# A change to a kernel

A Trainium2 kernel in raw Bass. Each change is traced through the code before it is run; then its result is given, and at the end why.

## The inputs

From the reference program:

~~~python
D_MODEL = 1024
BATCH = 1
SEQ = 1024
DEPTH = 1
HEAD_DIM = 64
N_HEADS_DIL = 8
N_HEADS_NA = 8
D_DIL = N_HEADS_DIL * HEAD_DIM
D_NA = N_HEADS_NA * HEAD_DIM
D_MIX = D_DIL + D_NA
DIL_PATTERNS = ((128, 1), (512, 4), (2048, 16))
DIL_BLOCK = 64
GRID_W = 64
NA_KH = 8
NA_KW = 16
NA_QCB = NA_KW
NA_KCB = 2 * NA_KW
D_FF = 2816
N_MOD = 9
DEEPNORM_ALPHA = (2.0 * DEPTH) ** 0.25
DEEPNORM_BETA = (8.0 * DEPTH) ** -0.25
LN_EPS = 1e-5
NEG_INF = -1e30
kernel_name = "hybrid_dilated_neighbourhood_macaron_encoder"
_drawn_inputs = setup_inputs
def setup_inputs(seed: int = 0) -> dict:
    key = jax.random.key(seed)
    ks = jax.random.split(key, 20)
    f32 = jnp.float32
    L, D = DEPTH, D_MODEL
    def nrm(k, shape, scale):
        return jax.random.normal(k, shape, f32) * scale
    x = nrm(ks[0], (BATCH, SEQ, D), 1.0)
    c = nrm(ks[1], (BATCH, D), 1.0)
    w_ada = nrm(ks[2], (L, D, N_MOD * D), D ** -0.5)
    b_ada = nrm(ks[3], (L, N_MOD * D), 0.02)
    ffn1_w_gate = nrm(ks[4], (L, D, D_FF), D ** -0.5 * DEEPNORM_BETA)
    ffn1_w_up = nrm(ks[5], (L, D, D_FF), D ** -0.5 * DEEPNORM_BETA)
    ffn1_w_down = nrm(ks[6], (L, D_FF, D), D_FF ** -0.5 * DEEPNORM_BETA)
    qk_a = nrm(ks[7], (L, D, 2 * D_DIL), D ** -0.5)
    v_a = nrm(ks[8], (L, D, D_DIL), D ** -0.5 * DEEPNORM_BETA)
    qk_b = nrm(ks[9], (L, D, 2 * D_NA), D ** -0.5)
    v_b = nrm(ks[10], (L, D, D_NA), D ** -0.5 * DEEPNORM_BETA)
    w_in = jnp.concatenate([qk_a, v_a, qk_b, v_b], axis=-1)
    rpb = nrm(ks[11], (L, N_HEADS_NA, 2 * NA_KH - 1, 2 * NA_KW - 1), 0.1)
    w_out = nrm(ks[12], (L, D_MIX, D), D_MIX ** -0.5 * DEEPNORM_BETA)
    ffn2_w_gate = nrm(ks[13], (L, D, D_FF), D ** -0.5 * DEEPNORM_BETA)
    ffn2_w_up = nrm(ks[14], (L, D, D_FF), D ** -0.5 * DEEPNORM_BETA)
    ffn2_w_down = nrm(ks[15], (L, D_FF, D), D_FF ** -0.5 * DEEPNORM_BETA)
    ln_g = 1.0 + nrm(ks[16], (L, 3, D), 0.02)
    ln_b = nrm(ks[17], (L, 3, D), 0.02)
    return {"x": x, "c": c, "w_ada": w_ada, "b_ada": b_ada,
            "ffn1_w_gate": ffn1_w_gate, "ffn1_w_up": ffn1_w_up, "ffn1_w_down": ffn1_w_down,
            "w_in": w_in, "rpb": rpb, "w_out": w_out,
            "ffn2_w_gate": ffn2_w_gate, "ffn2_w_up": ffn2_w_up, "ffn2_w_down": ffn2_w_down,
            "ln_g": ln_g, "ln_b": ln_b}
def setup_inputs(seed=0):
    import zlib
    import numpy as np
    out = dict(_drawn_inputs(seed))
    spreads = {}
    factors = {'b_ada': 8.0, 'rpb': 8.0}
    for name, (base, spread) in spreads.items():
        noise = np.random.default_rng([zlib.crc32(name.encode()), seed]).standard_normal(out[name].shape)
        drawn = base * np.exp(spread * noise) if base else spread * noise
        out[name] = __import__('jax').numpy.asarray(drawn.astype(out[name].dtype))
    for name, factor in factors.items():
        out[name] = (out[name] * factor).astype(out[name].dtype)
    return out
~~~

## The kernel

This version passes the check below. Parts that the changes do not touch are left out, as marked.

~~~python
from contextlib import ExitStack
import concourse.bass as bass
import concourse.mybir as mybir
import numpy as np
F32 = mybir.dt.float32
F32R = mybir.dt.float32r
ALU = mybir.AluOpType
ACT = mybir.ActivationFunctionType
AX = mybir.AxisListType
P = 128
S = 1024
D = 1024
F = 2816
N_MOD = 9
KT = D // P
TT = S // P
NB = 512
HALVES = S // NB
# ... lines 19 to 26 left out
HEADS = 8
# ... lines 28 to 55 left out
def dilated_bias():
# ... lines 57 to 62 left out
    for h, s in enumerate(slopes()):
# ... lines 64 to 81 left out
class Parts:
    def __init__(self, nc, stack):
        self.nc, self.stack = nc, stack
    def sb(self, name, shape, dt=F32):
        return self.stack.enter_context(self.nc.sbuf_tensor(name, shape, dt))
    def ps(self, name, shape, dt=F32):
        return self.stack.enter_context(self.nc.psum_tensor(name, shape, dt))
    def sem(self, name):
        return self.nc.alloc_semaphore(name=name)
def modulation_phase(nc, top, c, w_ada, b_ada, ident_in, rpb, mods, ident, cs, tab, mod_col, x, acc, nrm):
# ... lines 92 to 103 left out
    with ExitStack() as st:
# ... lines 105 to 111 left out
        raw = a.sb("m_raw", [HEADS, nr, nw])
        pad = a.sb("m_pad", [HEADS, TAB_R, TAB_W])
        sums = a.ps("m_sums", [P, 2, NB])
        turned = a.ps("m_turned_ps", [P, NB])
        block = st.enter_context(nc.Block())
        @block.sync
        def _(sp):
# ... lines 119 to 124 left out
            def load_x(t):
                sp.dma_start(acc[:, t, :], x[P * t:P * t + P, :]).then_inc(x_ld[t], 16)
# ... lines 127 to 140 left out
        def _(act):
            act.dma_start(ident[:, :], ident_in).then_inc(in_ld, 16)
            act.dma_start(raw[:, :, :], rpb[0]).then_inc(rpb_ld, 16)
# ... lines 144 to 151 left out
            for g in range(TT // 2):
                ln.root(act, g)
                for t in (2 * g, 2 * g + 1):
                    ln.normalise(act, nrm[:, t, :], acc[:, t, :], t)
            act.wait_ge(tab_st, 16 * QC)
        @block.tensor
        def _(pe):
# ... lines 159 to 170 left out
            nc.tensor.transpose(turned[:, 0:rows], grid[:, :], ident[0:rows, 0:rows]).then_inc(turned_s, 1)
        @block.vector
        def _(dve):
# ... lines 174 to 177 left out
            nc.vector.tensor_scalar(pad[:, r0:r0 + nr, c0:c0 + nw], raw[:, :, :], -1.0, None,
                                    ALU.mult).then_inc(neg, 1)
            def normalise(g):
                for t in (2 * g, 2 * g + 1):
                    dve.wait_ge(x_ld[t], 16)
                    ln.statistics(dve, acc[:, t, :], t)
# ... lines 184 to 201 left out
def columns_phase(nc, top, tag, first, n, mods, mod_col, ident):
# ... lines 203 to 205 left out
    with ExitStack() as st:
        a = Parts(nc, st)
        grid = a.sb(tag + "_grid", [rows, P])
        turned = a.ps(tag + "_turned", [P, NB])
# ... lines 210 to 214 left out
        def _(pe):
            pe.wait_ge(ld, 16)
            nc.tensor.transpose(turned[:, 0:rows], grid[:, :], ident[0:rows, 0:rows]).then_inc(turned_s, 1)
# ... lines 218 to 225 left out
class Normaliser:
# ... lines 227 to 238 left out
    def statistics(self, dve, of, t):
# ... lines 240 to 242 left out
        nc.vector.bn_stats(s_[:, 0:6], of[:, 0:NB])
        self.chained(dve, nc.vector.bn_stats(s_[:, 6:12], of[:, NB:D]))
# ... lines 245 to 264 left out
        self.nc.scalar.activation(to, of, ACT.Identity, bias=self.sm[:, t, 19:20],
                                  scale=self.sm[:, t, 18:19]).then_inc(self.normed, 1)
class Leaving:
    ON_POOL = 2
    def __init__(self, nc, top, a, tag, acc, rows, lng, lnb, out=None):
        self.nc, self.acc, self.rows, self.lng, self.lnb, self.out = nc, acc, rows, lng, lnb, out
# ... lines 271 to 274 left out
    def load(self, sp):
        for i, r in enumerate((self.lng, self.lnb)):
            sp.dma_start(self.rows[:, i, :], r.broadcast_to([P, D])).then_inc(self.bc_ld, 16)
    def store(self, sp):
        if self.out is None:
            return
        for t in range(TT):
# ... lines 282 to 285 left out
            sp.dma_start(self.out[P * t:P * t + P, :], self.acc[:, t, :]).then_inc(self.stored, 16)
        sp.wait_ge(self.stored, 16 * TT)
    def affine(self, pool):
        nc, acc, rows = self.nc, self.acc, self.rows
        pool.wait_ge(self.bc_ld, 32)
        for t in range(TT - 1):
            pool.wait_ge(self.ln.normed, t + 1)
            nc.gpsimd.tensor_tensor(acc[:, t, :], acc[:, t, :], rows[:, 0, :], ALU.mult).then_inc(self.gained, 1)
            if t < self.ON_POOL:
                pool.wait_ge(self.gained, t + 1)
                nc.gpsimd.tensor_tensor(acc[:, t, :], acc[:, t, :], rows[:, 1, :], ALU.add).then_inc(self.shifted_p, 1)
    def normalise(self, act):
        for g in range(TT // 2):
            self.ln.root(act, g)
            for t in (2 * g, 2 * g + 1):
                self.ln.normalise(act, self.acc[:, t, :], self.acc[:, t, :], t)
    def summed(self, dve, t):
        self.ln.statistics(dve, self.acc[:, t, :], t)
# ... lines 304 to 307 left out
        dve.wait_ge(self.bc_ld, 32)
        for t in range(self.ON_POOL, TT):
            self.shift(dve, t)
    def shift(self, dve, t):
        nc, acc = self.nc, self.acc
        if t < TT - 1:
            dve.wait_ge(self.gained, t + 1)
        else:
            dve.wait_ge(self.ln.normed, TT)
            nc.vector.tensor_tensor(acc[:, t, :], acc[:, t, :], self.rows[:, 0, :], ALU.mult).then_inc(self.gained_v, 1)
# ... lines 318 to 324 stand in the diff
    ready = nrm is not None
    tr_done, hi_done, lo_done = sem("tr"), sem("hi"), sem("lo")
    mod_done = [sem("mod_v"), sem("mod_s")]
    w_hi, w_lo = sem("w_hi"), sem("w_lo")
    G = TT // HALVES
    MB = 4
    with ExitStack() as st:
        a = Parts(nc, st)
        ln = Normaliser(nc, top, a, tag)
        if not ready:
            nrm = a.sb(tag + "_nrm", [P, TT, D])
        mod = a.sb(tag + "_mod", [P, MB, NB])
        turned = a.ps(tag + "_turned", [P, MB, NB])
        block = st.enter_context(nc.Block())
        def modulate(y, eng):
            eng.wait_ge(tr_done, y + 1)
            if y >= MB:
                eng.wait_ge(lo_done, y - MB + 1)
            m = 16 * enter + y % KT
            shift, scale = mod_col[:, m:m + 1], mod_col[:, m + 8:m + 9]
            if y % 2 == 0:
                nc.vector.tensor_scalar(mod[:, y % MB, :], turned[:, y % MB, :], scale, shift, ALU.mult,
                                        ALU.add).then_inc(mod_done[0], 1)
            else:
                nc.scalar.activation(mod[:, y % MB, :], turned[:, y % MB, :], ACT.Identity, bias=shift,
                                     scale=scale).then_inc(mod_done[1], 1)
        @block.sync
        def _(sp):
            if prefetch is not None:
                prefetch(sp)
            if store is not None:
                for t in range(TT):
                    sp.wait_ge(scaled, t + 1)
                    sp.dma_start(store[P * t:P * t + P, :], acc[:, t, :]).then_inc(stored, 16)
                sp.wait_ge(stored, 16 * TT)
            for s_, n in loaded:
                sp.wait_ge(s_, n)
        @block.gpsimd
        def _(pool):
            for t in range(TT):
                if not ready:
                    pool.wait_ge(ln.normed, t + 1)
                nc.gpsimd.tensor_scalar(acc[:, t, :], acc[:, t, :], ALPHA, 1.0, ALU.mult,
                                        ALU.mult).then_inc(scaled, 1)
                if split_first is not None and t == TT // 2 - 1:
                    raw, hi, lo = split_first
                    pool.wait_ge(w_hi, 1)
                    nc.gpsimd.tensor_tensor(lo, raw, hi.bitcast(F32), ALU.subtract).then_inc(w_lo, 1)
        @block.scalar
        def _(act):
            def high(y):
                if y % 2:
                    modulate(y, act)
                act.wait_ge(mod_done[y % 2], y // 2 + 1)
                nc.scalar.copy(ut_hi[:, y % KT, NB * (y // KT):NB * (y // KT) + NB],
                               mod[:, y % MB, :]).then_inc(hi_done, 1)
            for g in range(TT // 2):
# ... lines 382 to 385 left out
                        high(y)
                for t in (2 * g, 2 * g + 1) if not ready else ():
                    ln.normalise(act, nrm[:, t, :], acc[:, t, :], t)
                if split_first is not None and g == 1:
                    for s_, n in loaded:
                        act.wait_ge(s_, n)
                    nc.scalar.copy(split_first[1], split_first[0]).then_inc(w_hi, 1)
            for y in range(KT, 2 * KT):
                high(y)
# ... lines 395 to 400 stand in the diff
                    pe.wait_ge(mod_done[y % 2], (y - MB) // 2 + 1)
                for g in range(G):
                    last = nc.tensor.transpose(turned[:, y % MB, P * g:P * g + P],
                                               nrm[:, G * (y // KT) + g, P * (y % KT):P * (y % KT) + P],
                                               ident[:, :])
                last.then_inc(tr_done, 1)
        @block.vector
        def _(dve):
            def low(y):
                dve.wait_ge(hi_done, y + 1)
                cols = slice(NB * (y // KT), NB * (y // KT) + NB)
                nc.vector.tensor_tensor(ut_lo[:, y % KT, cols], mod[:, y % MB, :],
                                        ut_hi[:, y % KT, cols].bitcast(F32), ALU.subtract).then_inc(lo_done, 1)
            def blocks(ys):
                for y in ys:
                    if y % 2 == 0:
                        modulate(y, dve)
# ... lines 418 to 421 left out
            for g in range(TT // 2):
                for t in (2 * g, 2 * g + 1) if not ready else ():
                    ln.statistics(dve, acc[:, t, :], t)
# ... lines 425 to 427 left out
                    ln.coefficients(dve, g)
            blocks(range(KT, 2 * KT))
def ffn_views(w_gate, w_up, w_down):
    return (w_gate.rearrange("(k p) n -> p k n", p=P), w_up.rearrange("(k p) n -> p k n", p=P),
            w_down.rearrange("(f p) n -> p f n", p=P))
def ffn_prefetch(views, raw, raw_d, loaded):
    def prefetch(sp):
        gate_v, up_v, down_v = views
        sp.dma_start(raw[:, :, 0, :], gate_v[:, :, 0:2 * P]).then_inc(loaded, 16)
# ... lines 437 to 443 stand in the diff
    gu_mm, silu_done, mul_done = top.sem(tag + "_gu_mm"), top.sem(tag + "_silu"), top.sem(tag + "_mul")
    hid_hi_s, hid_lo_s = top.sem(tag + "_hid_hi"), top.sem(tag + "_hid_lo")
    d_mm, d_add = top.sem(tag + "_d_mm"), top.sem(tag + "_d_add")
    g_ld, g_half, scaled = top.sem(tag + "_g_ld"), top.sem(tag + "_g_half"), top.sem(tag + "_scaled")
    NT = TT * HALVES
    DB = 4 if ada is None else 3
    AW = 256
    if ada is not None:
        cs, w_ada, b_ada, mods = ada
        b_ld = top.sem(tag + "_b_ld")
        a_ld, a_mm, a_part = top.sem(tag + "_a_ld"), top.sem(tag + "_a_mm"), top.sem(tag + "_a_part")
        a_row, a_st = top.sem(tag + "_a_row"), top.sem(tag + "_a_st")
    gate_v, up_v, down_v = views
# ... lines 457 to 471 stand in the diff
            arow = a.sb(tag + "_arow", [33, 2, AW])
            am = a.ps(tag + "_am", [P, 2, AW])
            rows = aw[:, :, :].rearrange("p (i k) n -> p i (k n)", i=2)
        else:
            rows = a.sb(tag + "_rows", [P, 2, D])
        leaving = Leaving(nc, top, a, tag, acc, rows, lng, lnb, out)
        block = st.enter_context(nc.Block())
        @block.sync
        def _(sp):
            def load_gu(q):
                sp.wait_ge(w_lo[1], q)
                cols = bass.ds(q * 2 * P, 2 * P)
                sp.dma_start(raw[:, :, 0, :], gate_v[:, :, cols]).then_inc(ld_gu, 16)
                sp.dma_start(raw[:, :, 1, :], up_v[:, :, cols]).then_inc(ld_gu, 16)
            def load_d(q):
                sp.wait_ge(d_lo, q)
                sp.dma_start(raw_d[:, :, :], down_v[:, bass.ds(q * 2, 2), :]).then_inc(ld_d, 16)
            def load_b(r):
                if ada is not None:
                    sp.dma_start(arow[32:33, :, :].rearrange("p c n -> p (c n)"),
                                 b_ada[:, bass.ds(r * 2 * AW + M_FIRST, 2 * AW)]).then_inc(b_ld, 16)
            def store_row(r):
                if ada is not None:
# ... lines 495 to 498 left out
            if ada is None:
                sp.dma_start(gates[:, :], gate.broadcast_to([P, D])).then_inc(g_ld, 16)
            load_gu(1)
            for r in range(EARLY // 2 if ada is not None else 0):
                store_row(r)
                load_b(r + 1)
                if (r + 1) * 2 * AW == D:
                    sp.wait_ge(a_st, 16 * (r + 1))
                    sp.dma_start(gates[:, :], gate.broadcast_to([P, D])).then_inc(g_ld, 16)
# ... lines 508 to 516 left out
            if ada is not None:
# ... lines 518 to 522 left out
        def _(pool):
            def scale(q, first):
                if not first:
                    pool.wait_ge(ld_d, 16 * q)
                for i in range(2):
                    ins = nc.gpsimd.tensor_tensor(raw_d[:, i, :], raw_d[:, i, :], gates[:, :], ALU.mult)
                ins.then_inc(scaled, 1)
            def load_ada(c, first=False):
                if ada is not None:
                    if not first:
                        pool.wait_ge(a_mm, c)
                    pool.dma_start(aw[:, :, :], w_ada[:, :, bass.ds(c * AW + M_FIRST, AW)]).then_inc(a_ld, 16)
            pool.sem_inc(d_add, NT)
            for c in range(EARLY + 1):
                load_ada(c, c == 0)
            pool.wait_ge(g_ld, 16)
            nc.gpsimd.tensor_scalar(gates[:, :], gates[:, :], resid, 1.0, ALU.mult, ALU.mult).then_inc(g_half, 1)
            pool.wait_ge(g_half, 1)
            scale(0, True)
            load_ada(EARLY + 1)
            with pool.Fori(1, PAIRS) as q:
                load_ada(q * 2 + EARLY)
                scale(q, False)
                load_ada(q * 2 + (EARLY + 1))
            leaving.affine(pool)
        @block.scalar
        def _(act):
            def split_gu(q, i, first):
                if not first:
                    act.wait_ge(ld_gu, 32 * q)
                    act.wait_ge(gu_mm, 4 * q + 2 * i - 2)
                nc.scalar.copy(wh[:, i], raw[:, :, :, P * i:P * i + P]).then_inc(w_hi[i], 1)
            def split_d(q, first):
# ... lines 556 to 558 left out
                nc.scalar.copy(dh[:, :, :], raw_d[:, :, :]).then_inc(d_hi, 1)
            def silu(q, i, first):
                for half in range(2):
                    s_ = 4 * q + 2 * i + half
                    act.wait_ge(gu_mm, s_ + 1)
                    if not first:
                        act.wait_ge(mul_done, s_ - 1)
                    nc.scalar.activation(sil[:, half, :], gu[:, half, 0, :],
                                         ACT.Silu).then_inc(silu_done, 1)
            def split_hid(q, i, first):
                for half in range(2):
# ... lines 570 to 572 left out
                        act.wait_ge(d_mm, NT * q)
                    nc.scalar.copy(hid_hi[:, i, NB * half:NB * half + NB],
                                   prod[:, half, :]).then_inc(hid_hi_s, 1)
            def body(q, ahead):
                silu(q, 0, False)
                if ahead:
                    split_gu(q + 1, 0, False)
                split_hid(q, 0, False)
                split_d(q, False)
                silu(q, 1, False)
# ... lines 583 to 589 stand in the diff
            split_hid(0, 0, True)
            silu(0, 1, False)
            split_hid(0, 1, True)
            split_gu(1, 1, False)
            split_d(0, True)
            with act.Fori(1, PAIRS - 1) as q:
                body(q, True)
            body(PAIRS - 1, False)
            leaving.normalise(act)
        @block.vector
        def _(dve):
            def split_gu(q, i):
                dve.wait_ge(w_hi[i], q + 1)
                nc.vector.tensor_tensor(wl[:, i], raw[:, :, :, P * i:P * i + P], wh[:, i].bitcast(F32),
                                        ALU.subtract).then_inc(w_lo[i], 1)
            def split_d(q):
                dve.wait_ge(d_hi, q + 1)
                nc.vector.tensor_tensor(dl[:, :, :], raw_d[:, :, :], dh[:, :, :].bitcast(F32),
                                        ALU.subtract).then_inc(d_lo, 1)
            def mul(q, i, first, halves=(0, 1)):
                for half in halves:
# ... lines 611 to 614 left out
                    nc.vector.tensor_tensor(prod[:, half, :], sil[:, half, :], gu[:, half, 1, :],
                                            ALU.mult).then_inc(mul_done, 1)
            def split_hid(q, i):
                for half in range(2):
                    s_ = 4 * q + 2 * i + half
                    cols = slice(NB * half, NB * half + NB)
# ... lines 621 to 624 left out
            def add_down(q, tiles=range(TT)):
                for j in range(2 * tiles[0], 2 * tiles[-1] + 2):
                    t, half = j // 2, j % 2
                    cols = slice(NB * half, NB * half + NB)
                    dve.wait_ge(d_mm, NT * q + j + 1)
                    dve.wait_ge(d_add, NT * q + j + 1)
                    nc.vector.tensor_tensor(acc[:, t, cols], dp[:, j % DB, :], acc[:, t, cols],
                                            ALU.add).then_inc(d_add, 1)
            def modulation(r, i, first=False):
                if ada is None:
# ... lines 635 to 644 left out
            def body(q, ahead):
                mul(q, 0, False)
                add_down(q - 1)
                split_hid(q, 0)
                modulation(q + EARLY // 2, 0)
                split_d(q)
                if ahead:
                    split_gu(q + 1, 0)
                mul(q, 1, False)
                split_hid(q, 1)
# ... lines 655 to 661 stand in the diff
            modulation(0, 1, True)
            modulation(1, 0)
            mul(0, 0, True, [1])
            modulation(1, 1)
            split_gu(1, 0)
            split_hid(0, 0)
            modulation(2, 0)
            mul(0, 1, False, [0])
            modulation(2, 1)
            modulation(3, 0)
            mul(0, 1, False, [1])
            modulation(3, 1)
            split_hid(0, 1)
            split_gu(1, 1)
            split_d(0)
            with dve.Fori(1, PAIRS - 1) as q:
                body(q, True)
            body(PAIRS - 1, False)
            for t in range(TT):
                add_down(PAIRS - 1, [t])
                dve.wait_ge(d_add, NT * PAIRS + 2 * t + 2)
                leaving.summed(dve, t)
# ... lines 684 to 692 stand in the diff
                        pe.wait_ge(mul_done, s_ - 1)
                    for g in range(2):
                        for k in range(KT):
                            for n, (l, r) in enumerate(((wh, ut_hi), (wh, ut_lo), (wl, ut_hi))):
                                last = nc.tensor.matmul(gu[:, half, g, :], l[:, i, k, g, :],
                                                        r[:, k, cols], start=(k == 0 and n == 0),
                                                        stop=(k == KT - 1 and n == 2))
                        if g == 1:
                            last.then_inc(gu_mm, 1)
                        if between is not None:
                            between(2 * half + g)
            def down(q, first=False):
                pe.wait_ge(hid_lo_s, 4 * (q + 1))
                pe.wait_ge(d_lo, q + 1)
                for j in range(NT):
                    t, half = j // 2, j % 2
                    pe.wait_ge(d_add, NT * (q + 1) + max(j - DB + 1, 0))
                    for i in range(2):
                        for n, (l, r) in enumerate(((hid_hi, dh), (hid_hi, dl), (hid_lo, dh))):
                            last = nc.tensor.matmul(dp[:, j % DB, :], l[:, i, P * t:P * t + P],
                                                    r[:, i, NB * half:NB * half + NB],
                                                    start=(i == 0 and n == 0), stop=(i == 1 and n == 2))
                    last.then_inc(d_mm, 1)
            def modulate(r, i, first=False):
                if ada is None:
                    return
                pe.wait_ge(a_ld, 32 * r + 16 * i + 16)
                if not first:
                    pe.wait_ge(a_row, 2 * r + i)
                for n in range(KT // 4):
                    for j in range(4):
                        k = KT // 4 * j + n
                        last = nc.tensor.matmul(am[32 * j:32 * j + 1, i, :], cs[:, k:k + 1], aw[:, k, :],
# ... lines 726 to 732 stand in the diff
                modulate(q + EARLY // 2, 0)
                down(q - 1)
                gate_up(q, 1, False)
                modulate(q + EARLY // 2, 1)
            down(PAIRS - 1)
def band_start(t):
    return min(max(P * t - HD, 0), S - BAND)
def value_tiles_a():
    return ([(P * n, 1) for n in NAT] + [(o, 1) for o in OFFS]
            + [(CL * P * c + r, CL) for r in range(CL) for c in range(2)])
def products(dil, half):
    out = []
    if not dil:
        for cb in range(CBS // HALVES):
            for rc in range(ROWS // RC):
                users = [(cb * RBS + rb, rc - rb) for rb in range(RBS) if 0 <= rc - rb < KR // RC]
                out.append((rc * CBS + half * CBS // HALVES + cb, users, None))
        return out
    for v, (start, step) in enumerate(value_tiles_a()):
# ... lines 752 to 754 left out
        for t in range(TT // HALVES):
            w0 = band_start(half * TT // HALVES + t)
            users += [(t, ch) for ch in range(BAND // P) if w0 + P * ch == start]
        if users:
            out.append((v, users, None))
    for r in range(CL):
        for c in range(CK // P):
            out.append((len(NAT) + len(OFFS) + 2 * r + c, [(t, BAND // P + c) for t in range(TT // HALVES)], r))
    return out
def load_projections(eng, raw, w_in, at, loaded):
    w_v = w_in.rearrange("(k p) n -> p k n", p=P)
# ... lines 766 to 772 stand in the diff
    HT = TT // HALVES
    NV = A_VT if dil else (ROWS // RC) * CBS
    VB = 4
    NVG = -(-NV // VB)
    UN = 2 * HT
    NU = HALVES * UN
    NPJ = 3 * HALVES
    LAG = 3
    PROJECTED = (2, 1, 0)
    def sem(name):
        return top.sem(f"{tag}_{name}")
    w_ld, b_ld, w_hi, w_lo = sem("w_ld"), sem("b_ld"), sem("w_hi"), sem("w_lo")
    zeroed, pj_mm, pj_v, pj_s = sem("zeroed"), sem("pj_mm"), sem("pj_v"), sem("pj_s")
# ... lines 786 to 788 left out
    with ExitStack() as st:
        a = Parts(nc, st)
        raw, wh, wl = weights
# ... lines 792 to 797 left out
        y = a.sb(tag + "_y", [P, S])
        if dil:
            kc = a.sb("a_kc", [P, CL, CK])
            bias = a.sb("a_bias", [P, A_PAD])
        else:
            runs = a.sb("b_runs", [P, 2, RUN_R * TAB_W])
            mask = a.sb("b_mask", [P, RBS * 3, B_K])
            bias = a.sb("b_bias", [P, 2, RBS * 3, B_K])
            vc = a.sb("b_vc", [P, CBS, ROWS, KC])
        flat = scratch[:, :, :].rearrange("p t d -> p (t d)")
# ... lines 808 to 814 stand in the diff
        block = st.enter_context(nc.Block())
        def project(p, j, eng):
            on_vector = eng is nc.vector
            copy = nc.vector.tensor_copy if on_vector else nc.scalar.copy
            i = 0 if on_vector else 1
            for half in range(HALVES) if j == 0 else [i]:
                eng.wait_ge(pj_mm, NPJ * p + 2 * PROJECTED.index(j) + half + 1)
                if j == 0:
                    rows = slice(HD * i, HD * i + HD)
                    if dil:
                        to = q[rows, i, NB * half:NB * half + NB].rearrange("p (t r m) -> p t r m", r=CL, m=CQ)
                        of = pj[rows, half, :].rearrange("p (t m r) -> p t r m", r=CL, m=CQ)
                    else:
                        to = q[rows, i, :].rearrange("p (c b r w) -> p c b r w", c=CBS, b=RBS,
                                                     r=QR)[:, :, half]
                        of = pj[rows, half, :].rearrange("p (r c w) -> p c r w", r=QR, c=CBS)
# ... lines 831 to 834 left out
                elif j == 2 and not dil:
                    for cb in range(CBS):
                        ins = copy(vc[:, cb, QR * half:QR * half + QR, :],
                                   pj[:, half, :].rearrange("p (r c) -> p r c", c=COLS)[:, :, KC0[cb]:KC0[cb] + KC])
                else:
                    if j == 1 and dil:
                        m0 = CK // HALVES * half
                        copy(kc[:, :, m0:m0 + CK // HALVES], pj[:, half, :].rearrange("p (m r) -> p r m", r=CL))
                    ins = copy(kv[:, j - 1, NB * half:NB * half + NB], pj[:, half, :])
# ... lines 844 to 850 left out
        def _(sp):
            def pair(p, first, last):
                if not last or w_next is not None:
                    if not first:
                        sp.wait_ge(w_lo, p)
                    load_projections(sp, raw, w_in, w_next if last else (p + 1) * P + w_at, w_ld)
                if dil:
                    if not first:
                        sp.wait_ge(low, NU * p)
                    sp.dma_start(bias[:, :], bias_in[:, bass.ds(p, 1), :].rearrange("p o w -> p (o w)")
                                 ).then_inc(b_ld, 16)
                sp.wait_ge(y_out, HALVES * (p + 1))
                sp.dma_start(y_t[bass.ds(p + y_at, 1)].rearrange("o p s -> (o p) s"), y[:, :]
                             ).then_inc(y_st, 16)
            if not dil:
                sp.dma_start(mask[:, :, :], bias_in).then_inc(b_ld, 16)
            over_pairs(sp, pair)
            sp.wait_ge(y_st, 16 * HP)
        @block.gpsimd
        def _(pool):
            for i in range(2):
                nc.gpsimd.memset(q[HD * (1 - i):HD * (2 - i), i, :], 0.0).then_inc(zeroed, 1)
            if dil:
                return
            pool.wait_ge(zeroed, 2)
            for p in range(HP):
                if p >= 1:
                    pool.wait_ge(b_ready, 2 * RBS * 3 * p)
                for rr in range(QR):
                    at = (QR - 1 - rr) * TAB_W
                    pool.dma_start(runs[QC * rr:QC * rr + QC, :, 0:RUN],
                                   tab[:, 2 * p:2 * p + 2, at:at + RUN]).then_inc(r_ld, 16)
                pool.wait_ge(r_ld, 16 * QR * (p + 1))
# ... lines 884 to 897 left out
        def _(act):
            def split(p):
                act.wait_ge(w_ld, 48 * p)
                act.wait_ge(pj_mm, NPJ * p)
                nc.scalar.copy(wh[:, :, :, :], raw[:, :, :, :]).then_inc(w_hi, 1)
# ... lines 903 to 909 left out
            def turned_out(p, m, first):
                act.wait_ge(p_tr, NU * p + m + 1)
                half, n = m // UN, m % UN
                if n == 0 and not (first and half == 0):
                    act.wait_ge(pv, HALVES * p + half)
                nc.scalar.copy(pt[:, n % 2, n // 2], tr[:, n % 2, 0:W].rearrange("p (c q) -> p c q", c=NC)
                               ).then_inc(p_out, 1)
            def pair(p, first, last):
                project(p, 1, act)
                project(p, 0, act)
                for m in range(NU + LAG):
                    if m < NU:
                        exponential(p, m, first)
                    if m == UN + LAG and not (last and w_next is None):
# ... lines 924 to 931 left out
        def _(dve):
            def split(p):
                dve.wait_ge(w_hi, p)
                nc.vector.tensor_tensor(wl[:, :, :, :], raw[:, :, :, :], wh[:, :, :, :].bitcast(F32),
                                        ALU.subtract).then_inc(w_lo, 1)
# ... lines 937 to 979 left out
            def output(p, half, first):
                dve.wait_ge(pv, HALVES * p + half + 1)
                if half == 0 and not first:
                    dve.wait_ge(y_st, 16 * p)
                if dil:
                    to = y[:, NB * half:NB * half + NB].rearrange("p (t m r) -> p t r m", r=CL, m=CQ)
                    of = o[:, half, :].rearrange("p (t r m) -> p t r m", r=CL, m=CQ)
                    ins = nc.vector.tensor_copy(to, of)
                else:
                    n = CBS // HALVES
# ... lines 990 to 995 left out
            def pair(p, first, last):
# ... lines 997 to 999 left out
                for m in range(NU + 2):
                    step(p, m, first)
                    if m == UN + LAG and not (last and w_next is None):
# ... lines 1003 to 1011 left out
        def _(pe):
# ... lines 1013 to 1017 left out
            def project(p, j, half, first=False):
                x = 2 * PROJECTED.index(j) + half
                if x == 0 and not first:
                    pe.wait_ge(w_lo, p)
# ... lines 1022 to 1028 left out
                for k in range(KT):
                    for n, (l, r) in enumerate(((wh, ut_hi), (wh, ut_lo), (wl, ut_hi))):
                        last = nc.tensor.matmul(pj[:, half, :], l[:, k, j, :],
                                                r[:, k, NB * half:NB * half + NB],
                                                start=(k == 0 and n == 0), stop=(k == KT - 1 and n == 2))
                last.then_inc(pj_mm, 1)
# ... lines 1035 to 1040 left out
            def values(p, first):
# ... lines 1042 to 1044 left out
                for g in range(NVG):
                    if g >= 2:
                        pe.wait_ge(v_out, NVG * p + g - 1)
                    for v in range(VB * g, min(VB * g + VB, NV)):
                        at = P * (v - VB * g)
                        last = nc.tensor.transpose(tr[:, g % 2, at:at + P], value_source(v), ident[:, :])
# ... lines 1051 to 1071 left out
            def turn(p, m, first):
# ... lines 1073 to 1078 left out
                for c in range(NC):
                    last = nc.tensor.transpose(tr[:, b, P * c:P * c + P], pn[:, b, P * c:P * c + P],
                                               ident[:, :])
                last.then_inc(p_tr, 1)
            def multiply(p, half, first):
                pe.wait_ge(p_out, NU * p + UN * (half + 1))
                if not first:
                    pe.wait_ge(y_out, HALVES * (p - 1) + half + 1)
                todo = products(dil, half)
                for n, (v, users, cls) in enumerate(todo):
                    for i in range(2):
                        to = o[HD * i:HD * i + HD, half, :]
                        if cls is not None:
# ... lines 1092 to 1104 left out
            def pair(p, first, last):
                for half in range(HALVES):
                    project(p, 1, half)
                values(p, first)
                for half in range(HALVES):
                    project(p, 0, half)
                out_of_banks(p, NPJ)
                for m in range(NU + LAG):
                    if m < NU:
                        score(p, m, first)
                    if m >= LAG:
                        turn(p, m - LAG, first)
                    if NU - 1 <= m < NU - 1 + HALVES and not last:
                        project(p + 1, 2, m - (NU - 1))
# ... lines 1119 to 1125 stand in the diff
def output_projection_phase(nc, top, w_out, y_t, h_t, gate, ut_hi, ut_lo, acc, lng, lnb):
    y_ld = [top.sem(f"o_y_ld{b}") for b in range(2)]
    w_ld = [top.sem(f"o_w_ld{b}") for b in range(2)]
    g_ld, h_ld, scaled = top.sem("o_g_ld"), top.sem("o_h_ld"), top.sem("o_scaled")
    y_hi, y_lo, w_hi, w_lo = top.sem("o_y_hi"), top.sem("o_y_lo"), top.sem("o_w_hi"), top.sem("o_w_lo")
    mm, out = top.sem("o_mm"), top.sem("o_out")
    NT = TT * HALVES
    BANKS = 8
    with ExitStack() as st:
        a = Parts(nc, st)
# ... lines 1136 to 1138 left out
        wh = a.sb("o_wh", [P, KT, D], F32R)
        wl = a.sb("o_wl", [P, KT, D], F32R)
        ps = a.ps("o_ps", [P, BANKS, NB])
        leaving = Leaving(nc, top, a, "o", acc, a.sb("o_rows", [P, 2, D]), lng, lnb)
        block = st.enter_context(nc.Block())
        @block.sync
        def _(sp):
            for k in range(KT):
                b = k % 2
                if k >= 2:
                    sp.wait_ge(y_lo, k - 1)
                    sp.wait_ge(w_lo, k - 1)
                sp.dma_start(w[:, b, :], w_out[P * k:P * k + P, :]).then_inc(w_ld[b], 16)
                if k == 0:
                    sp.dma_start(gates[:, :], gate.broadcast_to([P, D])).then_inc(g_ld, 16)
                sp.dma_start(y[:, b, :], y_t[k]).then_inc(y_ld[b], 16)
            sp.dma_start(acc[:, :, :], h_t.rearrange("(t p) d -> p t d", p=P)).then_inc(h_ld, 16)
# ... lines 1156 to 1164 left out
        def _(act):
            for k in range(KT):
                act.wait_ge(y_ld[k % 2], 16 * (k // 2 + 1))
                nc.scalar.copy(ut_hi[:, k, :], y[:, k % 2, :]).then_inc(y_hi, 1)
                act.wait_ge(scaled, k + 1)
                nc.scalar.copy(wh[:, k, :], w[:, k % 2, :]).then_inc(w_hi, 1)
            leaving.normalise(act)
        @block.vector
        def _(dve):
            for k in range(KT):
                dve.wait_ge(y_hi, k + 1)
                nc.vector.tensor_tensor(ut_lo[:, k, :], y[:, k % 2, :], ut_hi[:, k, :].bitcast(F32),
                                        ALU.subtract).then_inc(y_lo, 1)
                dve.wait_ge(w_hi, k + 1)
                nc.vector.tensor_tensor(wl[:, k, :], w[:, k % 2, :], wh[:, k, :].bitcast(F32),
                                        ALU.subtract).then_inc(w_lo, 1)
            dve.wait_ge(h_ld, 16)
            for j in range(NT):
                cols = slice(NB * (j % 2), NB * (j % 2) + NB)
                dve.wait_ge(mm, j + 1)
                nc.vector.tensor_tensor(acc[:, j // 2, cols], ps[:, j % BANKS, :], acc[:, j // 2, cols],
# ... lines 1186 to 1192 left out
        def _(pe):
            def block_of(j, k):
                t, half = j // 2, j % 2
                for n, (l, r) in enumerate(((ut_hi, wh), (ut_hi, wl), (ut_lo, wh))):
                    last = nc.tensor.matmul(ps[:, j % BANKS, :], l[:, k, P * t:P * t + P],
                                            r[:, k, NB * half:NB * half + NB],
# ... lines 1199 to 1201 left out
            for k in range(KT):
                pe.wait_ge(w_lo, k + 1)
# ... lines 1204 to 1209 left out
def kernel_program(nc, x, c, w_ada, b_ada, g1, u1, d1, w_in, rpb, w_out, g2, u2, d2, ln_g, ln_b,
                   ident_in, a_bias, b_mask, out):
    mods = nc.dram_tensor("mods", [1, N_MOD * D], F32, kind="Internal").ap()
    h_t = nc.dram_tensor("scaled_h_before_mix", [S, D], F32, kind="Internal").ap()
    y_t = nc.dram_tensor("mixed_turned", [KT, P, S], F32, kind="Internal").ap()
    tab = nc.dram_tensor("bias_table", [QC, HEADS, TAB_R * TAB_W], F32, kind="Internal").ap()
    ada_v = w_ada.rearrange("l (k p) n -> p (l k) n", p=P)
    with ExitStack() as st:
        top = Parts(nc, st)
        mod_col = top.sb("mod_col", [P, 3 * 2 * KT])
        ident = top.sb("ident", [P, P])
        cs = top.sb("silu_c", [P, KT])
        acc = top.sb("acc", [P, TT, D])
        ut_hi = top.sb("ut_hi", [P, KT, S], F32R)
        ut_lo = top.sb("ut_lo", [P, KT, S], F32R)
# ... lines 1225 to 1235 stand in the diff
                    nrm = None
                    if start is not None:
# ... lines 1238 to 1249 stand in the diff
        with nc.cleanup_on_exit():
            columns_phase(nc, top, "c1", 1, 2, mods, mod_col, ident)
        with ExitStack() as inner:
            own = Parts(nc, inner)
            raw = own.sb("in_raw", [P, KT, 3, P])
# ... lines 1255 to 1271 stand in the diff
        ffn("f2", (g2, u2, d2), 2, None, None, out)
def kernel(x, c, w_ada, b_ada, ffn1_w_gate, ffn1_w_up, ffn1_w_down, w_in, rpb, w_out,
           ffn2_w_gate, ffn2_w_up, ffn2_w_down, ln_g, ln_b):
    import concourse.bacc as bacc
    from concourse.bass_utils import run_bass_kernel_spmd
    nc = bacc.Bacc("TRN2", target_bir_lowering=False, num_devices=1)
    arrays = dict(x=x, c=c, w_ada=w_ada, b_ada=b_ada, ffn1_w_gate=ffn1_w_gate, ffn1_w_up=ffn1_w_up,
                  ffn1_w_down=ffn1_w_down, w_in=w_in, rpb=rpb, w_out=w_out, ffn2_w_gate=ffn2_w_gate,
                  ffn2_w_up=ffn2_w_up, ffn2_w_down=ffn2_w_down, ln_g=ln_g, ln_b=ln_b)
    arrays.update(identity=np.eye(P, dtype=np.float32), dilated_bias=dilated_bias(),
# ... lines 1282 to 1286 left out
    kernel_program(nc, d["x"][0], d["c"], d["w_ada"], d["b_ada"], d["ffn1_w_gate"][0], d["ffn1_w_up"][0],
                   d["ffn1_w_down"][0], d["w_in"][0], d["rpb"], d["w_out"][0], d["ffn2_w_gate"][0],
                   d["ffn2_w_up"][0], d["ffn2_w_down"][0], d["ln_g"], d["ln_b"], d["identity"],
# ... lines 1290 to 1292 left out
~~~

## The check

Each version is built for the chip and then run in the instruction-level simulator with its race detector on. The run must end, and the outputs must be finite and agree with the reference within bounds. A version can fail by a data race, a semaphore race, a deadlock, NaN or inf, wrong values, a read of memory that it has not written, or a refusal by the build. The simulator fills memory that was never written with NaN and refuses most reads of bytes that still belong to an earlier tile.

## Change 1, to the kernel above

~~~diff
--- before.py
+++ after.py
@@ -318,7 +318,7 @@
             dve.wait_ge(self.gained_v, 1)
         nc.vector.tensor_tensor(acc[:, t, :], acc[:, t, :], self.rows[:, 1, :], ALU.add).then_inc(self.shifted_v, 1)
 def boundary_phase(nc, top, tag, acc, mod_col, ident, ut_hi, ut_lo, enter, nrm=None, store=None, prefetch=None,
-                   loaded=(), split_first=None):
+                   loaded=(), split_first=None, begin=None):
     def sem(name):
         return top.sem(f"{tag}_{name}")
     stored, scaled = sem("stored"), sem("scaled")
@@ -395,6 +395,14 @@
         @block.tensor
         def _(pe):
             for y in range(2 * KT):
+                if begin is not None and y >= KT:
+                    if y == KT:
+                        pe.wait_ge(lo_done, KT)
+                        pe.wait_ge(w_lo, 1)
+                        begin(0)
+                        begin(1)
+                    if y < 2 * KT - 2:
+                        begin(y - KT + 2)
                 if not ready:
                     pe.wait_ge(ln.normed, G * (y // KT + 1))
                 if y >= MB:
@@ -437,7 +445,10 @@
         sp.dma_start(raw[:, :, 1, :], up_v[:, :, 0:2 * P]).then_inc(loaded, 16)
         sp.dma_start(raw_d[:, :, :], down_v[:, 0:2, :]).then_inc(loaded, 16)
     return prefetch
-def ffn_phase(nc, top, tag, views, raw, raw_d, gate, resid, ut_hi, ut_lo, acc, ada, lng, lnb, out):
+def ffn_weights(a, tag):
+    return a.sb(tag + "_wh", [P, 2, KT, 2, P], F32R), a.sb(tag + "_wl", [P, 2, KT, 2, P], F32R)
+def ffn_phase(nc, top, tag, views, raw, raw_d, gate, resid, ut_hi, ut_lo, acc, ada, lng, lnb, out, gu,
+              begun=None):
     ld_gu, ld_d = top.sem(tag + "_ld_gu"), top.sem(tag + "_ld_d")
     w_hi, w_lo = [top.sem(f"{tag}_w_hi{i}") for i in range(2)], [top.sem(f"{tag}_w_lo{i}") for i in range(2)]
     d_hi, d_lo = top.sem(tag + "_d_hi"), top.sem(tag + "_d_lo")
@@ -457,15 +468,16 @@
     with ExitStack() as st:
         a = Parts(nc, st)
         gates = a.sb(tag + "_gates", [P, D])
-        wh = a.sb(tag + "_wh", [P, 2, KT, 2, P], F32R)
-        wl = a.sb(tag + "_wl", [P, 2, KT, 2, P], F32R)
+        if begun is not None:
+            wh, wl = begun
+        else:
+            wh, wl = ffn_weights(a, tag)
         dh = a.sb(tag + "_dh", [P, 2, D], F32R)
         dl = a.sb(tag + "_dl", [P, 2, D], F32R)
         hid_hi = a.sb(tag + "_hidh", [P, 2, S], F32R)
         hid_lo = a.sb(tag + "_hidl", [P, 2, S], F32R)
         sil = a.sb(tag + "_sil", [P, 2, NB])
         prod = a.sb(tag + "_prod", [P, 2, NB])
-        gu = a.ps(tag + "_gu", [P, 2, 2, NB])
         dp = a.ps(tag + "_dp", [P, DB, NB])
         if ada is not None:
             aw = a.sb(tag + "_aw", [P, KT, AW])
@@ -583,7 +595,9 @@
                 split_hid(q, 1, False)
                 if ahead:
                     split_gu(q + 1, 1, False)
-            for i in range(2):
+            if begun is not None:
+                act.sem_inc(w_hi[0], 1)
+            for i in range(2) if begun is None else [1]:
                 split_gu(0, i, True)
             silu(0, 0, True)
             split_gu(1, 0, False)
@@ -655,7 +669,9 @@
                 if ahead:
                     split_gu(q + 1, 1)
                 modulation(q + EARLY // 2, 1)
-            for i in range(2):
+            if begun is not None:
+                dve.sem_inc(w_lo[0], 1)
+            for i in range(2) if begun is None else [1]:
                 split_gu(0, i)
             modulation(0, 0, True)
             mul(0, 0, True, [0])
@@ -684,9 +700,9 @@
             leaving.finish(dve)
         @block.tensor
         def _(pe):
-            def gate_up(q, i, first, between=None):
+            def gate_up(q, i, first, between=None, halves=(0, 1)):
                 pe.wait_ge(w_lo[i], q + 1)
-                for half in range(2):
+                for half in halves:
                     s_ = 4 * q + 2 * i + half
                     cols = slice(NB * half, NB * half + NB)
                     if not first:
@@ -726,7 +742,9 @@
                                                 start=(n == 0), stop=(n == KT // 4 - 1),
                                                 skip_group_check=True)
                 last.then_inc(a_mm, 1)
-            gate_up(0, 0, True, lambda n: modulate(n // 2, n % 2, n == 0))
+            if begun is not None:
+                pe.sem_inc(gu_mm, 1)
+            gate_up(0, 0, True, lambda n: modulate(n // 2, n % 2, n == 0), (0, 1) if begun is None else (1,))
             gate_up(0, 1, False, lambda n: modulate(2 + n // 2, n % 2))
             with pe.Fori(1, PAIRS) as q:
                 gate_up(q, 0, False)
@@ -766,7 +784,7 @@
     for j in range(3):
         eng.dma_start(raw[:, :, j, :], w_v[:, :, bass.ds(at + j * D // 2, P)]).then_inc(loaded, 16)
 def attention_phase(nc, top, tag, w_in, w_at, w_next, y_at, ut_hi, ut_lo, scratch, ident, bias_in, tab, y_t,
-                    weights):
+                    weights, pj, begun):
     dil = tag == "a"
     NC = 4 if dil else 3
     W = NC * P
@@ -808,7 +826,6 @@
         pt_flat = flat[:, 0:2 * HT * W].rearrange("p (h x) -> p h x", h=2)
         pt = pt_flat.rearrange("p h (t c q) -> p h t c q", t=HT, c=NC)
         vt = flat[:, TT * D // 2:TT * D // 2 + NV * P].rearrange("p (v f) -> p v f", v=NV)
-        pj = a.ps(tag + "_pj", [P, 2, NB])
         sc = a.ps(tag + "_sc", [P, 2, NB])
         tr = a.ps(tag + "_tr", [P, 2, NB])
         o = a.ps(tag + "_o", [P, 2, NB])
@@ -1119,7 +1136,9 @@
                     if m - LAG == UN:
                         multiply(p, 0, first)
                 multiply(p, 1, first)
-            for half in range(HALVES):
+            if begun:
+                pe.sem_inc(pj_mm, 1)
+            for half in [1] if begun else range(HALVES):
                 project(0, 2, half, True)
             pe.wait_ge(zeroed, 2)
             over_pairs(pe, pair)
@@ -1225,11 +1244,21 @@
         common = (acc, mod_col, ident, ut_hi, ut_lo)
         def gate(j):
             return mods[:, (3 * j + 2) * D:(3 * j + 3) * D]
+        def first_products(k, wh, wl, gu):
+            for g in range(2):
+                for n, (l, r) in enumerate(((wh, ut_hi), (wh, ut_lo), (wl, ut_hi))):
+                    nc.tensor.matmul(gu[:, 0, g, :], l[:, 0, k, g, :], r[:, k, 0:NB], start=(k == 0 and n == 0),
+                                     stop=(k == KT - 1 and n == 2))
+        def first_values(k, wh, wl, pj):
+            for n, (l, r) in enumerate(((wh, ut_hi), (wh, ut_lo), (wl, ut_hi))):
+                nc.tensor.matmul(pj[:, 0, :], l[:, k, 2, :], r[:, k, 0:NB], start=(k == 0 and n == 0),
+                                 stop=(k == KT - 1 and n == 2))
         def ffn(tag, weights, j, ada, start, out):
             views = ffn_views(*weights)
             with ExitStack() as inner:
                 own = Parts(nc, inner)
                 first = top.sem(tag + "_first")
+                gu = own.ps(tag + "_gu", [P, 2, 2, NB])
                 raw = own.sb(tag + "_raw", [P, KT, 2, 2 * P])
                 raw_d = own.sb(tag + "_raw_d", [P, 2, D])
                 with ExitStack() as beginning:
@@ -1238,12 +1267,19 @@
                         nrm = Parts(nc, beginning).sb(tag + "_nrm", [P, TT, D])
                         with nc.cleanup_on_exit():
                             start(nrm)
+                    ahead, begun = {}, None
+                    if start is None:
+                        begun = wh, wl = ffn_weights(own, tag)
+                        ahead = dict(split_first=(raw[:, :, :, 0:P], wh[:, 0], wl[:, 0]),
+                                     begin=lambda k: first_products(k, wh, wl, gu))
                     with nc.cleanup_on_exit():
                         boundary_phase(nc, top, tag + "b", *common, enter=j, nrm=nrm,
-                                       prefetch=ffn_prefetch(views, raw, raw_d, first), loaded=[(first, 48)])
+                                       prefetch=ffn_prefetch(views, raw, raw_d, first), loaded=[(first, 48)],
+                                       **ahead)
                 with nc.cleanup_on_exit():
                     ffn_phase(nc, top, tag, views, raw, raw_d, gate(j), 0.5, ut_hi, ut_lo, acc, ada,
-                              lng=ln_g[0, j:j + 1, :], lnb=ln_b[0, j:j + 1, :], out=out)
+                              lng=ln_g[0, j:j + 1, :], lnb=ln_b[0, j:j + 1, :], out=out, gu=gu,
+                              begun=begun)
         ffn("f1", (g1, u1, d1), 0, (cs, ada_v, b_ada, mods),
             lambda nrm: modulation_phase(nc, top, c, ada_v, b_ada, ident_in, rpb, mods, ident, cs, tab, mod_col, x,
                                          acc, nrm), None)
@@ -1255,17 +1291,20 @@
             wh = own.sb("in_wh", [P, KT, 3, P], F32R)
             wl = own.sb("in_wl", [P, KT, 3, P], F32R)
             weights = tuple(x_[:, :, :, :] for x_ in (raw, wh, wl))
+            pj = own.ps("in_pj", [P, 2, NB])
             first = top.sem("in_first")
             at_b = 3 * D // 2
             with nc.cleanup_on_exit():
                 boundary_phase(nc, top, "b1", *common, enter=1, store=h_t,
                                prefetch=lambda sp: load_projections(sp, raw, w_in, 0, first),
-                               loaded=[(first, 48)], split_first=weights)
+                               loaded=[(first, 48)], split_first=weights,
+                               begin=lambda k: first_values(k, wh, wl, pj))
             with nc.cleanup_on_exit():
-                attention_phase(nc, top, "a", w_in, 0, at_b, 0, ut_hi, ut_lo, acc, ident, a_bias, None, y_t, weights)
+                attention_phase(nc, top, "a", w_in, 0, at_b, 0, ut_hi, ut_lo, acc, ident, a_bias, None, y_t, weights,
+                                pj, True)
             with nc.cleanup_on_exit():
                 attention_phase(nc, top, "b", w_in, at_b, None, HP, ut_hi, ut_lo, acc, ident, b_mask, tab, y_t,
-                                weights)
+                                weights, pj, False)
         with nc.cleanup_on_exit():
             output_projection_phase(nc, top, w_out, y_t, h_t, gate(1), ut_hi, ut_lo, acc,
                                     lng=ln_g[0, 1:2, :], lnb=ln_b[0, 1:2, :])
~~~

### Trace

1. The diff in order.
- `boundary_phase` gains `begin=None`. Its tensor block gains a wait on `lo_done` and `w_lo` at `y == KT`, plus the `begin(k)` calls.
- `ffn_weights` is factored out. `ffn_phase` takes `gu` and `begun`, and no longer allocates `gu` itself.
- Act, DVE and PE in `ffn_phase` replace the first split and the first half product by `sem_inc` on `w_hi[0]`, `w_lo[0]` and `gu_mm`.
- `gate_up` gains `halves`.
- `attention_phase` takes `pj` and `begun`. Its PE block does `sem_inc(pj_mm, 1)` and then only half 1.
- `kernel_program` adds `first_products` and `first_values`, allocates `gu` and `pj` outside the phases, and passes `split_first` and `begin`.

2. Are the PSUM banks enough? A bank holds 512 fp32 and there are eight.
- f1: `gu` [P,2,2,512] takes 4. With modulation's `sums` 2 and `turned` 1 that is 7 on the printed lines. With the boundary's `turned` (MB=4) it is 8. In the FFN with ada, `dp` 3 and `am` (2 x 256 fp32 = one bank) make 8.
- f2: 4+4 in the boundary; 4+4 (DB=4) in the FFN.
- Attention: `pj` 2 in the boundary with 4 makes 6; then 2+2+2+2 = 8.

All fit. Columns c1 precedes `pj`.

3. Does SBUF hold `wh` and `wl` of f2 alongside the boundary? Each is 2·8·2·128·4 = 16 KiB, so 32 KiB. The top tensors are 96 KiB (`acc`, `ut_hi`, `ut_lo`) and under 1 KiB of small ones. `raw` 16, `raw_d` 8, `nrm` 32 and `mod` 8 bring the sum to 192 KiB plus small statistics, against about 208 usable. In `ffn_phase` the two tensors only change owner, so its total stays. With `start` None nothing sits on `beginning` when `own` allocates, so the stack order holds too.

4. Names. `begun = wh, wl = ffn_weights(own, tag)` binds the pair to `begun` and unpacks it. The lambda reads `wh`, `wl`, `gu` of that call. For f1 `ahead` is empty and `begun` is None, so every old path is taken. The operands of `split_first` in f2 are `raw[:, :, :, 0:P]`, `wh[:, 0]`, `wl[:, 0]`, each [P,8,2,128], the same views that `split_gu` uses with i=0. Pool does the subtraction, all in SBUF, which is legal since none of it is PSUM.

5. Who writes `wh[:,0]` and `wl[:,0]` in f2 before they are read? Act at `g == 1` waits on `loaded` (48 from three DMAs of 16), copies and increments `w_hi`. Pool at t=3 does `pool.wait_ge(w_hi, 1)`, subtracts and increments `w_lo`. PE does `pe.wait_ge(w_lo, 1)`. The chain covers the DMA, `wh` and `wl`. Pool's wait needs normed 4 first, and act normalises t=2,3 before the copy, so there is no cycle.

6. Are the activations there? `first_products(k)` reads `r[:, k, 0:NB]` of both `ut_hi` and `ut_lo`, which are blocks y=0..7. `lo_done` rises once per `low(y)`, and each `low(y)` first waits `hi_done` for y+1. So `lo_done >= 8` covers both tensors for k=0..7. Later blocks y=8..15 write columns 512..1023, disjoint from the reads.

7. Can `pe.wait_ge(lo_done, KT)` deadlock? PE stands before transpose 8 and has issued transposes 0..7. Those need `ln.normed` 4 and `mod_done` of y-4. `modulate(7)` needs `lo_done` 4. Nothing in blocks 0..7 needs transpose 8. The question is whether DVE issues `low(7)` before `modulate(8)`, which waits `tr_done` 9. `blocks(range(KT, 2 * KT))` is a separate call at the end, so the first eight belong to an earlier call; the place of `low` in `blocks` and that call are among the left-out lines. If `low` lagged across the two calls it would hang. The printed lines give no such lag, and this remains the one unseen dependency. On act, `for y in range(KT, 2 * KT): high(y)` is also separate, and `high(7)` falls before it in the loop whose head is left out.

8. Coverage of k. At y=8: `begin(0)`, `begin(1)`, then `begin(2)`. At y=9: `begin(3)`. At y=11: `begin(5)`. At y=13: `begin(7)`. y=14 and 15 fail `y < 14`. Each k runs once and in order, start at k=0,n=0 and stop at k=7,n=2.

9. Does interleaving with transposes hurt the accumulation? The Trainium skill's PSUM page says a first matmul clears written bits over its own bank and quadrants only. `gu[:,0,0]`, `gu[:,0,1]`, `pj[:,0]` and each `turned` slot are whole separate banks. So the open groups keep their bits, and transposes into `turned` never clear them. Act and DVE read `turned` banks only, so no bank is shared with a running product. The product order of k and n matches `gate_up` and `project`, so the values are the same.

10. Is the result complete when read? The last `begin(7)` precedes the transposes of y=13..15 on PE, and the skill's TensorE page states that matmuls complete in program order. `modulate(15)` waits for `tr_done` 16, so the products have finished before that phase's last work.

11. Semaphore counts in f2.
- `gu_mm`: PE `sem_inc` gives 1, half 1 of `gate_up(0,0)` gives 2. Act `silu(0,0)` waits 1 then 2. `split_gu(1,0)` waits 4+0-2 = 2 before overwriting `wh[:,0]`, after half 1 has read it. For q=1,i=0 half 0, s_=4 meets 5 after `gate_up(0,1)` gives 3 and 4: unchanged.
- `w_hi[0]`: act's `sem_inc` gives 1, `split_gu(1,0)` gives 2, which DVE's `w_hi[i] >= q+1` for q=1 needs.
- `w_lo[0]`: DVE's `sem_inc` gives 1, met by PE `w_lo[0] >= 1`; the real one follows at 2.

Each `sem_inc` is the first on its engine for that semaphore, and later increments come from the same engine. The skill warns that a sequencer increment is no completion signal; here what it announces finished in the earlier phase, so nothing in flight is claimed.

12. Does a removed split leave a wait behind? `load_gu(1)` waits `w_lo[1] >= 1`, from `split_gu(0,1)`, still run through `[1]`. It overwrites all of `raw`, including columns 0:P. Pool's read of those ended in the boundary phase, whose PE wait on `w_lo` shows it finished.

13. The `between` callback. With halves `(1,)` only n=2,3 are called, so modulate for n=0,1 is skipped. `begun` is set only for f2, where ada is None and `modulate` returns at once. No ada row is lost.

14. Attention. For "a", `sem_inc` gives `pj_mm` 1, `project(0,2,1)` gives 2, matching the readers' `half + 1`. The six per pair still sum to NPJ. For "b" `begun` is False and the old path writes both halves of the same `pj`. `first_values` uses `l[:, k, 2, :]`, the j=2 weight that `project(0,2,...)` used; lines inside `project` are left out, but half 1 with first=True ran before too.

15. Weighing. No printed line gives a fault. The riskiest new access is PE reading `ut_hi`/`ut_lo` columns 0:512 and `wh`/`wl` inside the boundary phase, closed by `pe.wait_ge(lo_done, KT)` and `pe.wait_ge(w_lo, 1)`. The residual risk is a hang from the unseen placement of `low`. The forecast is that the version passes.

Verdict before the run: it passes the check (chance of passing: 86 in 100).

### Result

The version passed the check.

## Why change 1 passed

A near version failed with a semaphore race:

~~~text
SemaphoreRace: PE (I-3660) increments semaphore 107:a_pj_mm from 1 to 2 and is not ordered after DVE (I-3135)'s wait for it >= 1, which can be met by Pool (I-2785) (incremented it to 1) and also by this update: on hardware the wait may pass after either.
~~~

From that version to this one:

~~~diff
--- before.py
+++ after.py
@@ -546,8 +546,4 @@
                     pool.dma_start(aw[:, :, :], w_ada[:, :, bass.ds(c * AW + M_FIRST, AW)]).then_inc(a_ld, 16)
             pool.sem_inc(d_add, NT)
-            if begun is not None:
-                pool.sem_inc(w_hi[0], 1)
-                pool.sem_inc(w_lo[0], 1)
-                pool.sem_inc(gu_mm, 1)
             for c in range(EARLY + 1):
                 load_ada(c, c == 0)
@@ -600,4 +596,6 @@
                 if ahead:
                     split_gu(q + 1, 1, False)
+            if begun is not None:
+                act.sem_inc(w_hi[0], 1)
             for i in range(2) if begun is None else [1]:
                 split_gu(0, i, True)
@@ -672,4 +670,6 @@
                     split_gu(q + 1, 1)
                 modulation(q + EARLY // 2, 1)
+            if begun is not None:
+                dve.sem_inc(w_lo[0], 1)
             for i in range(2) if begun is None else [1]:
                 split_gu(0, i)
@@ -743,4 +743,6 @@
                                                 skip_group_check=True)
                 last.then_inc(a_mm, 1)
+            if begun is not None:
+                pe.sem_inc(gu_mm, 1)
             gate_up(0, 0, True, lambda n: modulate(n // 2, n % 2, n == 0), (0, 1) if begun is None else (1,))
             gate_up(0, 1, False, lambda n: modulate(2 + n // 2, n % 2))
@@ -884,6 +886,4 @@
         @block.gpsimd
         def _(pool):
-            if begun:
-                pool.sem_inc(pj_mm, 1)
             for i in range(2):
                 nc.gpsimd.memset(q[HD * (1 - i):HD * (2 - i), i, :], 0.0).then_inc(zeroed, 1)
@@ -1137,4 +1137,6 @@
                         multiply(p, 0, first)
                 multiply(p, 1, first)
+            if begun:
+                pe.sem_inc(pj_mm, 1)
             for half in [1] if begun else range(HALVES):
                 project(0, 2, half, True)
~~~

The place most likely to break is the set of bare increments that stand in for the work moved into the boundary phase. In the near version Pool did `pool.sem_inc(pj_mm, 1)`, while the later increments of `pj_mm` come from PE (`last.then_inc(pj_mm, 1)`). Nothing orders PE's half-1 product after Pool's increment or after DVE's wait, so DVE's wait for `pj_mm` >= 1 can be met by Pool's or by PE's. The message names exactly this: Pool brought 107:a_pj_mm to 1, PE takes it from 1 to 2, and DVE's wait >= 1 "can be met by" either.

In the passing version `pe.sem_inc(pj_mm, 1)` stands in PE's own stream before `project(0, 2, half, True)`, so value 1 is always that increment and 2 the product. The same edit puts `w_hi[0]` on act, `w_lo[0]` on DVE and `gu_mm` on PE, each the engine that makes the later increments. Of the three, `gu_mm` has the same shape in the near version: act's `silu(0, 0, True)` waits for 1, and no printed wait holds PE's half 1 back until then. No engine of f2 waits for `w_hi[0]` >= 1, and DVE's later increment of `w_lo[0]` follows PE's wait through `gu_mm` >= 2. The message names only `a_pj_mm`.

The rule, that an update able to meet a wait meant for an earlier update must be ordered after that update or that wait, comes from the message and the code. Two engines may share a semaphore where that holds: `pool.sem_inc(d_add, NT)` stays beside DVE's increments of `d_add`, and DVE waits for `d_add` before each of them. The data announced is real: `pe.wait_ge(lo_done, KT)` and `pe.wait_ge(w_lo, 1)` precede `begin(0)`, and the products precede the last transposes of that phase.

On a chip. No chip run of this version is shown, and a pass in the simulator leaves that open.

The trace in hindsight. The forecast was right. Step 11 decided it for f2: "later increments come from the same engine" is the point the near version violates. Step 14 gave `pj_mm` counts 1 and 2 but did not repeat the same-engine argument, although `pe.sem_inc(pj_mm, 1)` satisfies it.

In step 7, "`modulate(7)` needs `lo_done` 4" holds by `y - MB + 1` = 4.

Step 7 rested on left-out lines (the placement of `low`), and step 14 partly on those inside `project`. The pass settles the hang doubt of step 7 in the simulator.

To carry over. When finished work is replaced by a bare semaphore increment, check that it is issued, in program order, by the same engine that makes the later increments of that semaphore, or that those increments are ordered after it or after the waits it is to meet.
